# A change to a kernel

A Trainium2 kernel in raw Bass. Each change is traced through the code before it is run; then its result is given, and at the end why.

## The inputs

From the reference program:

~~~python
D_MODEL = 1024
BATCH = 1
SEQ = 1024
DEPTH = 1
DEC_BATCH = 1
DEC_SEQ = 64
PAST_LEN = 256
CHUNK = 64
HEAD_DIM = 64
QBLOCK = 128
EPS = 1e-6
A_HEADS = 4
B_HEADS = 4
B_KV_HEADS = 2
B_WINDOW = 128
B_PREV_CHUNKS = B_WINDOW // CHUNK
C_HEADS = 4
C_QK_DIM = HEAD_DIM // 2
D_HEADS = 4
D_PREV_CHUNKS = 8
D_BAND = D_PREV_CHUNKS * CHUNK
D_REL_CLIP = 128
T5_BUCKETS = 32
T5_MAX_DIST = 128
T5_HEADS = B_HEADS + C_HEADS
FFN_HIDDEN = -(-8 * D_MODEL // (3 * 256)) * 256
IN_SPLITS = (A_HEADS * HEAD_DIM, A_HEADS * HEAD_DIM, A_HEADS * HEAD_DIM,
             B_HEADS * HEAD_DIM, B_KV_HEADS * HEAD_DIM, B_KV_HEADS * HEAD_DIM,
             C_HEADS * HEAD_DIM, C_HEADS * HEAD_DIM, C_HEADS * HEAD_DIM,
             D_HEADS * HEAD_DIM, D_HEADS * HEAD_DIM, D_HEADS * HEAD_DIM)
IN_WIDTH = sum(IN_SPLITS)
MIX_WIDTH = (A_HEADS + B_HEADS + C_HEADS + D_HEADS) * HEAD_DIM
kernel_name = 'hybrid_stream_encoder_step'
F32 = jnp.float32
_drawn_inputs = setup_inputs
def setup_inputs(seed: int = 0) -> dict:
    key = jax.random.key(seed)
    ks = jax.random.split(key, 20)
    nrm = jax.random.normal
    lb = min(B_WINDOW, PAST_LEN)
    ld = min(D_BAND, PAST_LEN)
    return {
        'x_prompt': nrm(ks[0], (BATCH, SEQ, D_MODEL), F32),
        'x_sample': nrm(ks[1], (DEC_BATCH, DEC_SEQ, D_MODEL), F32),
        'cache_a_kv': nrm(ks[2], (DEPTH, DEC_BATCH, PAST_LEN, 2, A_HEADS, HEAD_DIM), F32),
        'cache_b_kv': nrm(ks[3], (DEPTH, DEC_BATCH, lb, 2, B_KV_HEADS, HEAD_DIM), F32),
        'cache_c_kv': nrm(ks[4], (DEPTH, DEC_BATCH, PAST_LEN, 2, C_HEADS, HEAD_DIM), F32),
        'cache_d_kv': nrm(ks[5], (DEPTH, DEC_BATCH, ld, 2, D_HEADS, HEAD_DIM), F32),
        'norm_attn_g': 1.0 + 0.02 * nrm(ks[6], (DEPTH, D_MODEL), F32),
        'w_in': nrm(ks[7], (DEPTH, D_MODEL, IN_WIDTH), F32) * D_MODEL ** -0.5,
        'w_out': nrm(ks[8], (DEPTH, MIX_WIDTH, D_MODEL), F32) * MIX_WIDTH ** -0.5,
        'b_sinks': 0.5 * nrm(ks[9], (DEPTH, B_HEADS), F32),
        'c_lambda': 0.1 * nrm(ks[10], (DEPTH, 4, C_QK_DIM), F32),
        'c_subln_g': 1.0 + 0.02 * nrm(ks[11], (DEPTH, HEAD_DIM), F32),
        'd_rel_bias': 0.1 * nrm(ks[12], (DEPTH, 2 * D_REL_CLIP + 1, D_HEADS), F32),
        't5_bias': 0.1 * nrm(ks[13], (T5_BUCKETS, T5_HEADS), F32),
        'norm_ffn_g': 1.0 + 0.02 * nrm(ks[14], (DEPTH, D_MODEL), F32),
        'w_gate': nrm(ks[15], (DEPTH, D_MODEL, FFN_HIDDEN), F32) * D_MODEL ** -0.5,
        'w_up': nrm(ks[16], (DEPTH, D_MODEL, FFN_HIDDEN), F32) * D_MODEL ** -0.5,
        'w_down': nrm(ks[17], (DEPTH, FFN_HIDDEN, D_MODEL), F32) * FFN_HIDDEN ** -0.5,
        'final_norm_g': 1.0 + 0.02 * nrm(ks[18], (D_MODEL,), F32),
    }
def setup_inputs(seed=0):
    import zlib
    import numpy as np
    out = dict(_drawn_inputs(seed))
    spreads = {}
    factors = {'norm_attn_g': 2.732,
     'b_sinks': 64.0,
     'c_lambda': 5.618,
     'c_subln_g': 6.926,
     'd_rel_bias': 8.0,
     'norm_ffn_g': 4.244,
     'final_norm_g': 8.433,
     'cache_a_kv': 2.687}
    for name, (base, spread) in spreads.items():
        noise = np.random.default_rng([zlib.crc32(name.encode()), seed]).standard_normal(out[name].shape)
        drawn = base * np.exp(spread * noise) if base else spread * noise
        out[name] = __import__('jax').numpy.asarray(drawn.astype(out[name].dtype))
    for name, factor in factors.items():
        out[name] = (out[name] * factor).astype(out[name].dtype)
    return out
~~~

## The kernel

This version passes the check below. Parts that the changes do not touch are left out, as marked.

~~~python
from contextlib import ExitStack
import numpy as np
import concourse.bass as bass
from concourse import mybir
F32 = mybir.dt.float32
F32R = mybir.dt.float32r
ALU = mybir.AluOpType
ACT = mybir.ActivationFunctionType
AX = mybir.AxisListType.X
P = 128
D_MODEL = 1024
SEQ = 1024
DEC = 64
PAST = 256
ROWS = SEQ + DEC
NT = 9
ND = D_MODEL // P
IN_WIDTH = 2816
NIN = IN_WIDTH // P
FFN = 2816
NF = FFN // P
CHUNKS = [(0, 384), (384, 384), (768, 320)]
EPS = 1e-6
NEG = -1e30
LAM_INIT = 0.2
STRIP = 384
QT = {"A": 0, "B": 6, "C": 10, "D": 16}
KTILE = {"A": 2, "B": 8, "C": 12, "D": 18}
K_TILES = [2, 3, 8, 12, 13, 18, 19]
V_TILES = [4, 5, 9, 14, 15, 20, 21]
KC = {"A": 0, "B": 2, "C": 3, "D": 5}
ROW_OFF = {"A": 0, "B": 256, "C": 384, "D": 640}
KV_W = 896
O_TILES = [0, 1, 6, 7, 10, 11, 16, 17]
REACH = {"A": 99, "B": 1, "C": 99, "D": 4}
SAMPLE = 8
def rows_of(j):
    return P if j < NT - 1 else DEC
# ... lines 39 to 56 left out
    def key_width(self, b):
        return P if b < self.past else self.last_w
def plan_jobs():
    jobs, units = [], []
    for mixer in "ABCD":
        for i in range(NT):
            for head in range(4):
                unit = []
                for part in range(2 if mixer == "C" else 1):
                    jobs.append(Job(len(jobs), mixer, i, head, part))
                    unit.append(jobs[-1])
                units.append(unit)
    return jobs, units
def build(nc, x_prompt, x_sample, cache_a, cache_b, cache_c, cache_d, norm_attn_g, w_in, w_out,
# ... lines 71 to 74 left out
    NJ, NU = len(jobs), len(units)
# ... lines 76 to 79 left out
    def unit_at(r):
        return ends.get(r)
    def block_at(r):
        u = unit_at(r)
        return u if u is not None and units[u][0].head == 3 else None
    T_LAG, PV_LAG, NORM_LAG, OT_LAG = 2, 3, 4, 5
# ... lines 86 to 97 left out
    with ExitStack() as ctx:
        def sem(name):
            return ctx.enter_context(nc.semaphore(name))
        def sb(name, shape, dt=F32, to=None):
            return (to or ctx).enter_context(nc.sbuf_tensor(name, shape, dt))
        acc = ctx.enter_context(nc.psum_tensor("acc", [P, 8 * 512], F32))
        def bank(b, width=512, rows=P, at=0):
            return acc[0:rows, b * 512 + at:b * 512 + at + width]
        ident = sb("ident", [P, P])
# ... lines 107 to 143 left out
        hT = sb("hT", [P, NIN, ROWS], F32, r2)
# ... lines 145 to 167 left out
        bias_early = sb("bias_early", [P, 12, 2 * P], F32, p1)
        p1.close()
        K_SLOTS = 6
# ... lines 171 to 177 left out
        o_rows = sb("o_rows", [P, 2, 256], F32, p3)
        probs_e = sb("probs_e", [P, 2, D_MODEL], F32, p3)
        oT_one = sb("oT_one", [64, 2, P], F32, p3)
        p3.close()
        p4 = ExitStack()
        wo_hi = sb("wo_hi", [P, ND, D_MODEL], F32R, p4)
        p4.close()
        dn_hi = sb("dn_hi", [P, 2, D_MODEL], F32R)
        dn_lo = sb("dn_lo", [P, 2, D_MODEL], F32R)
        ffn_raw = sb("ffn_raw", [P, 6, D_MODEL], F32)
        RAW = [4, 5, 0, 1, 2, 3]
        x_in = [hT[:, 13 + j, 0:D_MODEL] for j in range(NT)]
        xs1 = [hT[:, 9 + s, 0:D_MODEL] for s in range(3)]
        xg1 = [hT[:, (8, 12)[s // 2], 512 * (s % 2):512 * (s % 2) + 512] for s in range(4)]
        select = [hT[:, 1 + c, 0:STRIP] for c in range(4)]
        strips = hT[0:4, 2:5, STRIP:2 * STRIP]
        flip = hT[:, 1, STRIP:STRIP + P]
        table = hT[:, 1, 512:544].rearrange("p (c h) -> p c h", c=4)
        hankel = [hT[:, 5 + g, 0:D_MODEL] for g in range(3)]
        SELECT_ROWS = (32, P, P, 1)
        prob_slot = [hT[:, 9, 0:D_MODEL], probs_x[:], probs_e[:, 0, :], probs_e[:, 1, :]]
        keep_scan = [hT[:, 4, 0:D_MODEL + 1], hT[:, 5, 0:D_MODEL + 1]]
        pt_hi = [hT_r[:, 14 + s, 0:D_MODEL].rearrange("p (b q) -> p b q", q=P) for s in range(2)]
        pt_lo = [hT_r[:, 20 + s, 0:D_MODEL].rearrange("p (b q) -> p b q", q=P) for s in range(2)]
        WO_TILE = [2, 3, 4, 5, 8, 12, 0, 1]
        EARLY_WO = 6
        wo_raw = [hT[:, t, 0:D_MODEL] for t in WO_TILE]
        wo_lo = [hT_r[:, t, 0:D_MODEL] for t in WO_TILE]
        xs2 = hT[:, 10:12, 0:D_MODEL]
        xg2 = hT[:, 9, 0:D_MODEL].rearrange("p (s n) -> p s n", s=2)
        consts_in = sem("consts_in")
        x_loaded = [sem(f"x_loaded{j}") for j in range(NT)]
        ident_ready = sem("ident_ready")
        consts_ready = sem("consts_ready")
        sq_done = sem("sq_done")
        ms_done = sem("ms_done")
        rstd_ready = sem("rstd_ready")
        xs_ready = sem("xs_ready")
        xt_ready = sem("xt_ready")
# ... lines 217 to 222 left out
        proj_ready = sem("proj_ready")
        proj_copied = sem("proj_copied")
# ... lines 225 to 230 left out
        hankel_in = sem("hankel_in")
        flipped = sem("flipped")
# ... lines 233 to 240 left out
        bias_copied = sem("bias_copied")
# ... lines 242 to 304 left out
        def x_dram(j):
            return xp[j] if j < NT - 1 else xsm
# ... lines 307 to 318 left out
        def kv_target(m, j):
            if j == NT - 1:
                t = kv_sample[m]
                return t[t.shape[0] - DEC:t.shape[0]]
            t = kv_prompt[m]
            at = j * P - (SEQ - t.shape[0])
            return t[at:at + P] if at >= 0 else None
        N_KROW = [sum(kv_target(m, j) is not None for m in "ABCD") for j in range(NT)]
        block = ctx.enter_context(nc.Block())
        N_CACHE = 7
        prep = []
        n_eng = {"act": 0, "dve": 0}
        def add_prep(kind, info, engine):
            prep.append((kind, info, engine, n_eng[engine]))
            n_eng[engine] += 1
        def add_rows(kind, tiles):
            for j in range(NT):
                add_prep(kind, (j, 0, tiles[:4]), "act")
                add_prep(kind, (j, 4, tiles[4:]), "dve")
# ... lines 338 to 340 left out
        V_PREP = len(prep)
        add_rows("v", V_TILES)
        def wait_prep(eng, n):
            _, _, engine, index = prep[n]
            eng.wait_ge(prep_act if engine == "act" else prep_dve, index + 1)
        def copy_prep(eng, copy, n, kind, info, done):
            eng.wait_ge(prep_ready, n + 1)
            if kind == "c":
                b, lo, hi = info
                copy(kT_cache[:, lo:hi, b * P:(b + 1) * P],
                     bank(n % 4, P * (hi - lo)).rearrange("p (k n) -> p k n", n=P)).then_inc(done, 1)
                return
            j, at, tiles = info
# ... lines 354 to 356 left out
            dst = k_rows[0:rows, j % K_SLOTS] if kind == "k" else v_rows[0:rows, j]
            copy(dst[:, at * P:at * P + w], bank(n % 4, w, rows)).then_inc(done, 1)
        def qk_parts(m):
            t, k, c = QT[m], KTILE[m], KC[m]
            def cut(at, to):
                cols = slice(at, to)
                parts = [(hT[:, t + i, cols], q_hi[:, i, cols], hT_r[:, t + i, cols]) for i in range(2)]
                if m == "B":
                    return parts + [(hT[:, k, cols], k_hi[:, 0, cols], hT_r[:, k, cols]),
                                    (kT_swap[:, cols], k_hi[:, 1, cols], kT_swap_r[:, cols])]
                return parts + [(hT[:, k + i, cols], k_hi[:, i, cols], hT_r[:, k + i, cols]) for i in range(2)]
# ... lines 368 to 372 left out
        def v_parts(m):
            w, at = width[m], ROW_OFF[m]
            old = slice(1, 2) if m == "B" else slice(0, 2)
            new = [(v_rows[:, x:y, at:at + w], v_hi[:, x:y, 0:w], v_rows_r[:, x:y, at:at + w])
                   for x, y in ((0, EARLY_BLOCKS), (EARLY_BLOCKS, 5), (5, NT - 1))]
            return new + [
                    (v_rows[0:DEC, NT - 1, at:at + w], v_hi[0:DEC, NT - 1, 0:w], v_rows_r[0:DEC, NT - 1, at:at + w]),
                    (v_cache[:, old, at:at + w], v_hi[:, NT + old.start:NT + 2, 0:w], v_cache_r[:, old, at:at + w])]
        OUT_SPLITS = [("o", e, c) for e in range(2) for c in range(3)] + [("o", e, 0) for e in range(2, ND)]
        OUT_SPLITS += [("w", e, None) for e in range(ND)]
        OUT_SPLITS += [("o", e, c) for c in (1, 2) for e in range(2, ND)]
        CHUNK_SPLITS = [12, 18, 24]
        EARLY_BLOCKS = 2
        EARLY_ROWS = EARLY_BLOCKS * P
        QK_PARTS, QK_EARLY = 10, 4
        V_PARTS, V_EARLY = 5, 1
        V_ROUND = 2
# ... lines 390 to 404 left out
        def wait_weights(eng, u):
            mixer = units[u][0].mixer
            if mixer == "A":
                eng.wait_ge(weights_ready, u + 1)
            elif mixer == "C":
                eng.wait_ge(combined, u + 1 - first_unit["C"])
            else:
                eng.wait_ge(exp_done, units[u][-1].n + 1)
# ... lines 413 to 418 left out
        def slot_free(eng, n):
            if n >= 4:
                eng.wait_ge(batch_ready, last_batch_of_unit[unit_of[n - 4]] + 1)
        @block.sync
        def _(sp):
            def load_x(j):
                sp.dma_start(x_in[j][0:rows_of(j)], x_dram(j)).then_inc(x_loaded[j], 16)
            def load_win(s):
                sp.dma_start(win_raw[:, s], win_v[:, :, s * P:(s + 1) * P]).then_inc(win_loaded[s], 16)
            load_x(0)
            sp.dma_start(gain_attn[:], norm_attn_g.rearrange("l (d p) -> p (l d)", p=P),
                         allow_slow_non_contiguous=True).then_inc(consts_in, 16)
            load_x(1)
            load_x(2)
            sp.dma_start(table[0:32, 0], t5_bias).then_inc(select_in, 16)
            rel = d_rel_bias.rearrange("l r h -> (l r) h")
            for c, n in ((0, P), (1, P), (2, 1)):
                sp.dma_start(table[0:n, 1 + c, 0:4], rel[c * P:c * P + n]).then_inc(select_in, 16)
            for c, n in enumerate(SELECT_ROWS):
                sp.dma_start(select[c][0:n], bias_select[c, 0:n]).then_inc(select_in, 16)
            load_win(0)
            for j in range(3, NT):
                load_x(j)
            load_win(1)
            sp.dma_start(gain_ffn[:], norm_ffn_g.rearrange("l (d p) -> p (l d)", p=P),
                         allow_slow_non_contiguous=True).then_inc(consts_in, 16)
            sp.dma_start(sinks[:], bass.AP(b_sinks.tensor, 0, [[0, P], [1, 4]])).then_inc(consts_in, 16)
            sp.dma_start(subln[:], bass.AP(c_subln_g.tensor, 0, [[0, P], [1, 64]])).then_inc(consts_in, 16)
            sp.dma_start(lam_in[:], bass.AP(c_lambda.tensor, 0, [[0, P], [1, 128]])).then_inc(consts_in, 16)
            sp.wait_ge(strip_copied, 3)
            sp.dma_start(strips_dram, strips).then_inc(strips_out, 16)
            sp.wait_ge(strips_out, 16)
            for g in range(3):
                sp.dma_start(hankel[g].rearrange("p (h n) -> p h n", h=4),
                             bass.AP(strips_dram.tensor, g * STRIP, [[1, P], [3 * STRIP, 4], [1, 2 * P]]))\
                    .then_inc(hankel_in, 16)
            def cached(which, kv, done):
                for m in "ABCD":
                    for b in range(2):
                        if m == "B" and b == 0:
                            continue
                        rows = cache_v[m][0:P] if m == "B" else cache_v[m][b * P:(b + 1) * P]
                        at = ROW_OFF[m]
                        sp.dma_start(which[:, b, at:at + width[m]], rows[:, kv]).then_inc(done, 16)
            cached(k_cache, 0, cache_in)
            for m in "BD":
# ... lines 465 to 481 left out
            for m in "ABCD":
# ... lines 483 to 489 left out
                if m == "A":
                    cached(v_cache, 1, vcache_in)
                    for a, b in ((0, 64), (64, 0)):
                        sp.dma_start(kT_swap[a:a + 64, 0:ROWS], hT[b:b + 64, KTILE["B"], :]).then_inc(swap_in, 16)
                        sp.dma_start(kT_swap[a:a + 64, ROWS:ROWS + P], kT_cache[b:b + 64, KC["B"], P:2 * P])\
                            .then_inc(swap_in, 16)
# ... lines 496 to 507 left out
            def load_ffn(i, s):
                if s < 4:
                    src = (wg_v, wu_v)[s % 2][:, :, bass.ds((i * 2 + s // 2) * P, P)]
                    dst = ffn_raw[:, RAW[s]].rearrange("p (d n) -> p d n", n=P)
                else:
                    src = wd_v[bass.ds((i * 2 + (s - 4)) * P, P), :]
                    dst = ffn_raw[:, RAW[s]]
                sp.dma_start(dst, src).then_inc(raw_loaded[s], 16)
            for s in range(2):
                load_ffn(0, s)
# ... lines 518 to 539 left out
        def _(pe):
            def split_product(out, a_hi, a_lo, b_hi, b_lo, first, last):
                pe.matmul(out, a_hi, b_hi, start=first, stop=False)
                pe.matmul(out, a_hi, b_lo, start=False, stop=False)
                return pe.matmul(out, a_lo, b_hi, start=False, stop=last)
            def turn_x(xs, ready, used, done, base):
                def tile(j):
                    n = rows_of(j)
                    pe.wait_ge(ready, j + 1)
                    for half in range(2):
                        t = 2 * j + half
                        if t >= 4:
                            pe.wait_ge(used, t - 3)
                        for q in range(4):
                            d = 4 * half + q
                            mm = pe.transpose(bank(base + t % 4, n, at=q * P),
                                              xs(j)[0:n, d * P:(d + 1) * P], ident[0:n, 0:n])
                        mm.then_inc(done, 1)
                return tile
            pe.wait_ge(ident_ready, 2)
            first_turn = turn_x(lambda j: xs1[j % 3], xs_ready, xg_ready, xt_ready, 0)
            def project(u_done, s, first, chunks=range(3)):
                pe.wait_ge(win_split, u_done + (s + 1))
                for c in chunks:
                    at, n = CHUNKS[c]
                    if first and s == 0:
                        pe.wait_ge(xlo_ready, (6, 12, 18)[c])
                    if not (first and s == 0):
                        pe.wait_ge(proj_copied, u_done * 3 + (3 * s + c - 2))
                    out = bank(4 + c, n)
                    for d in range(ND):
                        mm = split_product(out, win_hi[:, s, d], win_lo[:, s, d],
                                           xhi[:, d, at:at + n], xlo[:, d, at:at + n], d == 0, d == ND - 1)
                    mm.then_inc(proj_ready, 1)
            def strip(g):
                if g:
                    pe.wait_ge(strip_copied, g)
                for c in ((0,), (0,), (1, 2, 3))[g]:
                    n = SELECT_ROWS[c]
                    mm = pe.matmul(bank(7, STRIP, 4), table[0:n, c, (0, 4, 0)[g]:(4, 8, 4)[g]], select[c][0:n],
                                   start=c < 2, stop=c in (0, 3))
                mm.then_inc(strip_ready, 1)
            def flip_bias(k):
                if k:
                    pe.wait_ge(bias_copied, k)
                pe.matmul(bank(7), flip, hankel[k // 2][:, 512 * (k % 2):512 * (k % 2) + 512],
                          start=True, stop=True).then_inc(flipped, 1)
            for j in range(3):
                first_turn(j)
            pe.wait_ge(select_in, 16 * 8)
            strip(0)
            first_turn(3)
            strip(1)
            project(0, 0, True, [0])
            first_turn(4)
            strip(2)
            first_turn(5)
            first_turn(6)
            project(0, 0, True, [1])
            pe.wait_ge(flip_ready, 2)
            pe.wait_ge(hankel_in, 48)
            flip_bias(0)
            first_turn(7)
            flip_bias(1)
            first_turn(8)
            flip_bias(2)
            project(0, 0, True, [2])
            for k in range(3, 6):
                flip_bias(k)
            project(0, 1, True)
            with pe.Fori(1, NIN // 2) as i:
                for s in range(2):
                    project(i * 2, s, False)
            pe.wait_ge(proj_copied, 3 * NIN)
            for n, (kind, info, _, _) in enumerate(prep):
                if n >= 4:
                    wait_prep(pe, n - 4)
                if kind in "kv":
                    j, _, tiles = info
                    for t, tile in enumerate(tiles):
                        mm = pe.transpose(bank(n % 4, P, rows_of(j), t * P),
                                          hT[:, tile, j * P:j * P + rows_of(j)], ident[:])
                else:
                    b, lo, hi = info
# ... lines 624 to 696 left out
            def turn_value(u):
                n = units[u][0].rows
                pe.wait_ge(oT_copied, u + 1)
                pe.transpose(bank(6 + u % 2, 64, n, 256), oT_one[:, u % 2, 0:n], ident[0:64, 0:64])\
                    .then_inc(oT_turned, 1)
            def turn_out(u):
                job = units[u][0]
                n = batches[("o", u)]
                pe.wait_ge(out_done, u + 1)
                pe.wait_ge(batch_copied, n - 1)
                for t in range(2):
                    mm = pe.transpose(bank(4 + n % 2, job.rows, at=t * P),
                                      o_rows[0:job.rows, (u // 4) % 2, t * P:(t + 1) * P],
                                      ident[0:job.rows, 0:job.rows])
                mm.then_inc(batch_ready, 1)
# ... lines 712 to 777 left out
        def batch_parts(u, b):
            job, n = units[u][0], batches[("p", u, b)]
            lo, hi = 4 * b, min(4 * b + 4, job.blocks)
            src = bank(4 + n % 2).rearrange("p (t q) -> p t q", q=P)
            if job.i != SAMPLE:
                return [(src[:, 0:hi - lo], (slice(None), slice(lo, hi)))]
            parts = [(src[:, 0:hi - 1 - lo, 0:DEC], (slice(None), slice(lo, hi - 1), slice(0, DEC)))]
            return parts + [(src[0:DEC, hi - 1 - lo, 0:DEC], (slice(0, DEC), hi - 1, slice(0, DEC)))]
        @block.scalar
        def _(act):
            def square(j, src, junk, col, done):
                n = rows_of(j)
                act.activation(junk[0:n], src[0:n], ACT.Square, accum_out=sumsq[0:n, col:col + 1])\
                    .then_inc(done, 1)
            def high_part(t, src, dst, ready, done):
                act.wait_ge(ready, t + 1)
                n = rows_of(t // 2)
                half = t % 2
                j = t // 2
                act.copy(dst[:, 4 * half:4 * half + 4, j * P:j * P + n],
                         src.rearrange("p (q n) -> p q n", n=P)[:, :, 0:n]).then_inc(done, 1)
            def copy_bias(k):
                act.wait_ge(flipped, k + 1)
                act.copy(bias_early[:, 2 * k:2 * k + 2], bank(7).rearrange("p (h n) -> p h n", n=2 * P))\
                    .then_inc(bias_copied, 1)
            for j in range(NT + 1):
                if j < NT:
                    act.wait_ge(x_loaded[j], 16)
                    if j >= 3:
                        act.wait_ge(xt_ready, 2 * (j - 2))
                    square(j, x_in[j], xs1[j % 3], j, sq_done)
                if j:
                    for t in (2 * j - 2, 2 * j - 1):
                        high_part(t, xg1[t % 4], xhi, xg_ready, xhi_ready)
                if j >= 7:
                    copy_bias(j - 7)
            def copy_proj(u, s):
                for c, (at, n) in enumerate(CHUNKS):
                    act.wait_ge(proj_ready, u * 3 + (c + 1))
                    act.activation(hT[:, bass.ds(u, 1), at:at + n], bank(4 + c, n).rearrange("p (o n) -> p o n", o=1),
                                   ACT.Identity, scale=evac_scale[:, bass.ds(u, 1)]).then_inc(proj_copied, 1)
            act.wait_ge(consts_ready, 2)
            copy_proj(0, 0)
            for k in range(3, 6):
                copy_bias(k)
            with act.Fori(1, NIN) as u:
                copy_proj(u, 0)
            act.wait_ge(lam_step, 2)
            act.activation(lam[:, 2:4], lam[:, 0:2], ACT.Exp).then_inc(lam_exp, 1)
            for n, (kind, info, engine, _) in enumerate(prep):
                if engine == "act":
                    copy_prep(act, act.copy, n, kind, info, prep_act)
            def probabilities(job):
                slot_free(act, job.n)
                w, n = job.width, job.rows
                src = acc[0:n, 2 * (job.n % 2) * 512:2 * (job.n % 2) * 512 + w]
                dst = prob_slot[job.n % 4][0:n, 0:w]
                if job.mixer == "A":
                    act.wait_ge(scores_ready, job.n + 1)
                    act.activation(dst, src, ACT.Sigmoid).then_inc(exp_done, 1)
                else:
                    if job.mixer == "B":
# ... lines 840 to 845 left out
            def high_qk(m, at, to):
                if at == 0:
                    if m != "A":
                        act.wait_ge(scores_ready, first_job[m])
                    if m == "B":
                        act.wait_ge(swap_in, 64)
                for src, high, _ in qk_parts(m)[at:to]:
                    act.copy(high, src).then_inc(qk_hi_ready, 1)
            def high_v(m, at, to):
                if at == 0:
                    if m != "A":
                        act.wait_ge(pv_done, first_unit[m])
                    act.wait_ge(vrow_out[m], 16 * sum(kv_target(m, j) is not None for j in range(NT)))
                    act.wait_ge(vcache_in, 16 * N_CACHE)
                for src, high, _ in v_parts(m)[at:to]:
                    act.copy(high, src).then_inc(v_hi_ready, 1)
            act.wait_ge(prep_dve, n_eng["dve"])
            act.wait_ge(bias_moved, 1)
            for slot in range(K_SLOTS):
                act.wait_ge(krow_out[slot], 16 * sum(N_KROW[slot::K_SLOTS]))
            for r in range(rounds):
# ... lines 867 to 869 left out
                if u is not None:
                    n = units[u][0].rows
                    act.wait_ge(pv_done, u + 1)
                    if u >= 2:
                        act.wait_ge(oT_turned, u - 1)
                    act.copy(oT_one[:, u % 2, 0:n], bank(6 + u % 2, n, 64)).then_inc(oT_copied, 1)
                if r < NJ and jobs[r].mixer == "A":
                    probabilities(jobs[r])
# ... lines 878 to 890 left out
            for kind, e, c in OUT_SPLITS:
                if kind == "o":
                    at, n = CHUNKS[c]
                    act.copy(ohi[:, e, at:at + n], hT[:, O_TILES[e], at:at + n]).then_inc(o_hi_ready, 1)
                else:
                    act.wait_ge(wo_loaded[e], 16)
                    act.copy(wo_hi[:, e], wo_raw[e]).then_inc(wo_hi_ready, 1)
            for j in range(NT + 1):
                if j < NT:
# ... lines 900 to 906 left out
            def ffn(i, first, last):
                for q in range(6):
                    at, n = CHUNKS[q % 3]
                    act.wait_ge(gu_ready, i * 6 + (q + 1))
                    if not (first and q < 2):
                        act.wait_ge(prod_done, i * 6 + (q - 1))
                    act.activation(silu[:, q % 2, 0:n], bank(2 * (q % 2), n), ACT.Silu).then_inc(silu_done, 1)
                    act.wait_ge(prod_done, i * 6 + (q + 1))
                    if not first:
                        act.wait_ge(down_ready, i * 18)
                    act.copy(h_hi[:, q // 3, at:at + n], prod[:, q % 2, 0:n]).then_inc(h_hi_ready, 1)
            act.wait_ge(xlo2_ready, 2 * NT)
            ffn(0, True, False)
            with act.Fori(1, NF // 2) as i:
                ffn(i, False, False)
            for j in range(NT):
                act.wait_ge(y_added, 18 * (NF // 2 - 1) + 2 * j + 2)
                if j:
                    act.wait_ge(sq3_done, j)
                square(j, x1[:, j], sq_junk, 2 * NT + j, sq3_done)
        @block.vector
        def _(dve):
            steps = [0]
            def step(ins):
                steps[0] += 1
                ins.then_inc(vec_step, 1)
                dve.wait_ge(vec_step, steps[0])
            def scale_rows(j, src, dst, ready, col, done):
                n = rows_of(j)
                dve.wait_ge(ready, j + 1)
                dve.tensor_scalar(dst[0:n], src[0:n], rstd[0:n, col:col + 1], None, ALU.mult).then_inc(done, 1)
            def gain(t, base, gains, dst, slots, ready, lo_ready, done):
                n, half = rows_of(t // 2), t % 2
                dve.wait_ge(ready, t + 1)
                if t >= slots:
                    dve.wait_ge(lo_ready, t - slots + 1)
                src = bank(base + t % 4).rearrange("p (q n) -> p q n", n=P)[:, :, 0:n]
                g = gains[:, 4 * half:4 * half + 4].rearrange("p (q o) -> p q o", o=1).to_broadcast([P, 4, n])
                dve.tensor_tensor(dst.rearrange("p (q n) -> p q n", n=P)[:, :, 0:n], src, g, ALU.mult)\
                    .then_inc(done, 1)
            def split_raw(raw, hi, lo, hi_sem, hi_count, done):
                dve.tensor_copy(hi, raw).then_inc(hi_sem, 1)
                dve.wait_ge(hi_sem, hi_count)
                dve.tensor_tensor(lo, raw, hi.bitcast(F32), ALU.subtract).then_inc(done, 1)
            dve.memset(evac_scale[:], 1.0).then_inc(consts_ready, 1)
            dve.wait_ge(consts_ready, 1)
# ... lines 953 to 955 left out
            def copy_strip(g):
                dve.wait_ge(strip_ready, g + 1)
                src = bank(7, STRIP, 4)
                if g == 0:
                    dve.tensor_scalar(strips[:, g], src, -1.0, None, ALU.mult).then_inc(strip_copied, 1)
                    return
                step(dve.tensor_copy(c_var[0:4, g:g + 1], bank(7, 1, 4)))
                dve.tensor_scalar(strips[:, g], src, c_var[0:4, g:g + 1], -1.0, ALU.subtract, ALU.mult)\
                    .then_inc(strip_copied, 1)
            def split_win(u, s, first):
                dve.wait_ge(win_loaded[s], (u - s) * 8 + 16)
                if not first:
                    dve.wait_ge(proj_ready, u * 3 - 3)
                split_raw(win_raw[:, s], win_hi[:, s], win_lo[:, s], win_hi_ready, u + 1, win_split)
            for j in range(NT + 1):
                if j < NT:
                    scale_rows(j, x_in[j], xs1[j % 3], rstd_ready, j, xs_ready)
                if j:
                    for t in (2 * j - 2, 2 * j - 1):
                        gain(t, 0, gain_attn, xg1[t % 4], 4, xt_ready, xlo_ready, xg_ready)
                if j in (3, 4, 5):
                    copy_strip(j - 3)
                if j in (2, 6):
                    split_win(j // 4, j // 4, True)
            with dve.Fori(1, NIN // 2) as i:
                for s in range(2):
                    split_win(i * 2 + s, s, False)
            dve.wait_ge(consts_in, 80)
            for k in range(2):
# ... lines 985 to 1018 left out
            def scan(job):
                n, w = job.rows, job.width
                dve.wait_ge(keep_masked, job.n + 1)
                if job.n >= 2:
                    dve.wait_ge(weights_ready, job.n - 1)
                k = prob_slot[job.n % 4][0:n, 0:w]
                out = keep_scan[job.n % 2][0:n, D_MODEL - w:D_MODEL]
                dve.tensor_tensor_scan(out[:, ::-1], k[:, ::-1], k[:, ::-1], 1.0, ALU.mult, ALU.bypass)\
                    .then_inc(keep_scanned, 1)
            def combine(u):
                a, b = units[u]
                n = a.rows
                dve.wait_ge(exp_done, b.n + 1)
                step(dve.reciprocal(row_inv[0:n, a.n:b.n + 1], row_sum[0:n, a.n:b.n + 1]))
                step(dve.tensor_scalar(row_inv[0:n, b.n:b.n + 1], row_inv[0:n, b.n:b.n + 1],
                                       row_sum[0:n, a.n:a.n + 1], lam[0:n, 5:6], ALU.mult, ALU.mult))
                e0 = prob_slot[a.n % 4][0:n, 0:a.width]
                e1 = prob_slot[b.n % 4][0:n, 0:a.width]
                dve.scalar_tensor_tensor(e0, e1, row_inv[0:n, b.n:b.n + 1], e0, ALU.mult, ALU.add)\
                    .then_inc(combined, 1)
            def output(u):
# ... lines 1040 to 1045 left out
                if job.mixer == "A":
                    dve.wait_ge(oT_turned, u + 1)
                    dve.tensor_copy(dst, src).then_inc(out_done, 1)
                    return
                if job.mixer in "BD":
# ... lines 1051 to 1053 left out
                if job.mixer in "BD":
                    dve.tensor_scalar(dst, src, inv, None, ALU.mult).then_inc(out_done, 1)
                    return
                step(dve.tensor_scalar(dst, src, inv, None, ALU.mult))
# ... lines 1058 to 1064 left out
            def sq_small(n):
                return hT[0:n, 9, D_MODEL:D_MODEL + 64]
            def low_qk(m, at, to):
                for i, (src, high, low) in enumerate(qk_parts(m)[at:to], at):
                    dve.wait_ge(qk_hi_ready, QK_PARTS * "ABCD".index(m) + i + 1)
                    dve.tensor_tensor(low, src, high.bitcast(F32), ALU.subtract).then_inc(qk_split, 1)
            def low_v(m, at, to):
                for i, (src, high, low) in enumerate(v_parts(m)[at:to], at):
                    dve.wait_ge(v_hi_ready, V_PARTS * "ABCD".index(m) + i + 1)
                    dve.tensor_tensor(low, src, high.bitcast(F32), ALU.subtract).then_inc(v_split, 1)
# ... lines 1075 to 1112 left out
            def split_gu(i, s):
                dve.wait_ge(raw_loaded[s], i * 16 + 16)
                split_raw(ffn_raw[:, RAW[s]].rearrange("p (d n) -> p d n", n=P), gu_hi[:, s], gu_lo[:, s],
                          gu_hi_ready, i * 4 + (s + 1), gu_split)
            def split_dn(i, s):
                dve.wait_ge(raw_loaded[4 + s], i * 16 + 16)
                split_raw(ffn_raw[:, RAW[4 + s]], dn_hi[:, s], dn_lo[:, s], dn_hi_ready, i * 2 + (s + 1), dn_split)
            for j in range(NT + 1):
                if j < NT:
                    n = rows_of(j)
                    dve.wait_ge(x1_loaded[j], 16)
                    for half in range(2):
# ... lines 1125 to 1129 left out
                        part = x1[0:n, j, 512 * half:512 * half + 512]
                        dve.tensor_tensor(part, bank(t % 4, 512, n), part, ALU.add).then_inc(x1_added, 1)
                    scale_rows(j, x1[:, j], xs2[:, j % 2], rstd2_ready, NT + j, xs2_ready)
                if j:
                    for t in (2 * j - 2, 2 * j - 1):
                        gain(t, 4, gain_ffn, xg2[:, t % 2], 2, xt2_ready, xlo2_ready, xg2_ready)
            def final(j):
                n = rows_of(j)
                dve.wait_ge(rstd3_ready, j + 1)
                if j == 0:
                    dve.wait_ge(gain_fin_in, 16)
                if j >= 2:
                    dve.wait_ge(y_stored[j % 2], 16 * (j // 2))
                dve.scalar_tensor_tensor(y_out[0:n, j % 2], x1[0:n, j], rstd[0:n, 2 * NT + j:2 * NT + j + 1],
                                         gain_fin[0:n], ALU.mult, ALU.mult).then_inc(y_ready, 1)
            def ffn(i, first, last):
# ... lines 1146 to 1158 left out
                for j in range(NT):
                    n = rows_of(j)
                    for half in range(2):
# ... lines 1162 to 1165 left out
                        part = x1[0:n, j, 512 * half:512 * half + 512]
                        dve.tensor_tensor(part, bank(4 + m % 4, 512, n), part, ALU.add).then_inc(y_added, 1)
                    if j in (1, 3) and not last:
                        split_gu(i + 1, 2 + j // 2)
# ... lines 1170 to 1184 left out
        def _(pool):
# ... lines 1186 to 1190 left out
            pool.wait_ge(ident_ready, 3)
            pool.memset(flip, 0.0).then_inc(flip_ready, 1)
            pool.wait_ge(flip_ready, 1)
            pool.affine_select(out=flip, in_=flip, compare_op=ALU.not_equal, fill=1.0, base=1 - P,
                               pattern=[[1, P]], channel_multiplier=1).then_inc(flip_ready, 1)
            def inverse_root(j, base, sq, ms, done):
                n = rows_of(j)
                c = slice(base + j, base + j + 1)
                pool.wait_ge(sq, j + 1)
                pool.tensor_scalar(meansq[0:n, c], sumsq[0:n, c], 1.0 / D_MODEL, EPS, ALU.mult, ALU.add)\
                    .then_inc(ms, 1)
                pool.wait_ge(ms, j + 1)
                pool.tensor_tensor(rstd[0:n, c], meansq[0:n, c], minus_half[0:n, 0:1], ALU.pow).then_inc(done, 1)
            def low_part(t, src, hi, lo, hi_ready, done):
                n, half, j = rows_of(t // 2), t % 2, t // 2
                pool.wait_ge(hi_ready, t + 1)
                to = (slice(None), slice(4 * half, 4 * half + 4), slice(j * P, j * P + n))
                pool.tensor_tensor(lo[to], src.rearrange("p (q n) -> p q n", n=P)[:, :, 0:n],
                                   hi[to].bitcast(F32), ALU.subtract).then_inc(done, 1)
            for j in range(NT + 1):
                if j < NT:
                    inverse_root(j, 0, sq_done, ms_done, rstd_ready)
                if j:
                    for t in (2 * j - 2, 2 * j - 1):
                        low_part(t, xg1[t % 4], xhi, xlo, xhi_ready, xlo_ready)
            pool.wait_ge(bias_copied, 6)
            pool.wait_ge(proj_ready, 3 * NIN)
            pool.tensor_copy(bias[:], bias_early[:]).then_inc(bias_moved, 1)
            pool.wait_ge(bias_moved, 1)
            pool.memset(bias[0:64, :, P + 64:2 * P], -NEG).then_inc(bias_ready, 1)
            pool.memset(bias[64:P, 0:4, 0:64], -NEG).then_inc(bias_ready, 1)
            pool.wait_ge(bias_ready, 2)
            for r in range(rounds):
                if r < NJ and jobs[r].mixer == "A":
                    job = jobs[r]
                    n = job.rows
# ... lines 1227 to 1230 left out
                if 1 <= r <= NJ and jobs[r - 1].mixer == "A":
# ... lines 1232 to 1235 left out
                    pool.tensor_tensor(prob_slot[(r - 1) % 4][0:n, 0:w], scan[:, D_MODEL - w + 1:D_MODEL + 1],
                                       scan[:, D_MODEL - w:D_MODEL], ALU.subtract).then_inc(weights_ready, 1)
            for u, unit in enumerate(units):
                if unit[0].mixer == "C":
# ... lines 1240 to 1254 left out
def t5_buckets(rel):
    n = np.abs(rel)
    f = np.float32
    large = 8 + (np.log(np.maximum(n, 1).astype(f) / f(8)) / f(np.log(16.0)) * f(8)).astype(np.int32)
    return (rel > 0) * 16 + np.where(n < 8, n, np.minimum(large, 15))
def selection():
    rel = np.arange(STRIP - 1) - 255
    out = np.zeros((4, 128, STRIP), np.float32)
    cols = np.arange(STRIP - 1)
    out[0, t5_buckets(rel), cols] = 1.0
    row = np.clip(-rel, -128, 128) + 128
    out[1 + row // 128, row % 128, cols] = 1.0
    return out
_INS = ['x_prompt', 'x_sample', 'cache_a_kv', 'cache_b_kv', 'cache_c_kv', 'cache_d_kv', 'norm_attn_g', 'w_in',
        'w_out', 'b_sinks', 'c_lambda', 'c_subln_g', 'd_rel_bias', 't5_bias', 'norm_ffn_g', 'w_gate', 'w_up',
        'w_down', 'final_norm_g']
_OUTS = [(1, 1024, 1024), (1, 64, 1024), (1, 1, 1024, 2, 4, 64), (1, 1, 128, 2, 2, 64), (1, 1, 1024, 2, 4, 64),
         (1, 1, 512, 2, 4, 64), (1, 1, 64, 2, 4, 64), (1, 1, 128, 2, 2, 64), (1, 1, 64, 2, 4, 64),
         (1, 1, 256, 2, 4, 64)]
def kernel(**inputs):
# ... lines 1275 to 1280 left out
    for name in _INS:
        a = _np.ascontiguousarray(inputs[name])
        arrays[f"in_{name}_dram"] = a
        args.append(nc.dram_tensor(f"in_{name}_dram", a.shape, _mybir.dt.from_np(a.dtype), kind="ExternalInput").ap())
    a = selection()
    arrays["in_select_dram"] = a
    args.append(nc.dram_tensor("in_select_dram", a.shape, _mybir.dt.from_np(a.dtype), kind="ExternalInput").ap())
    args.append(nc.dram_tensor("strips_dram", (4, 3, STRIP), _mybir.dt.float32, kind="Internal").ap())
    for i, shape in enumerate(_OUTS):
        args.append(nc.dram_tensor(f"out_{i}_dram", shape, _mybir.dt.float32, kind="ExternalOutput").ap())
# ... lines 1291 to 1294 left out
~~~

## The check

Each version is built for the chip and then run in the instruction-level simulator with its race detector on. The run must end, and the outputs must be finite and agree with the reference within bounds. A version can fail by a data race, a semaphore race, a deadlock, NaN or inf, wrong values, a read of memory that it has not written, or a refusal by the build. The simulator fills memory that was never written with NaN and refuses most reads of bytes that still belong to an earlier tile.

## Change 1, to the kernel above

~~~diff
--- before.py
+++ after.py
@@ -189,12 +189,14 @@
         x_in = [hT[:, 13 + j, 0:D_MODEL] for j in range(NT)]
         xs1 = [hT[:, 9 + s, 0:D_MODEL] for s in range(3)]
         xg1 = [hT[:, (8, 12)[s // 2], 512 * (s % 2):512 * (s % 2) + 512] for s in range(4)]
-        select = [hT[:, 1 + c, 0:STRIP] for c in range(4)]
-        strips = hT[0:4, 2:5, STRIP:2 * STRIP]
-        flip = hT[:, 1, STRIP:STRIP + P]
-        table = hT[:, 1, 512:544].rearrange("p (c h) -> p c h", c=4)
+        squares = hT[:, 0, 0:D_MODEL]
+        select = [hT[:, 2 + c // 2, STRIP * (c % 2):STRIP * (c % 2) + STRIP] for c in range(4)]
+        strips = hT[0:4, 4:6].rearrange("h t n -> h (t n)")[:, 0:3 * STRIP].rearrange("h (g n) -> h g n", g=3)
+        flip = hT[:, 3, 2 * STRIP:2 * STRIP + P]
+        table = hT[:, 3, 896:928].rearrange("p (c h) -> p c h", c=4)
         hankel = [hT[:, 5 + g, 0:D_MODEL] for g in range(3)]
         SELECT_ROWS = (32, P, P, 1)
+        FLIP_BANK = (7, 0, 1, 2, 3, 7)
         prob_slot = [hT[:, 9, 0:D_MODEL], probs_x[:], probs_e[:, 0, :], probs_e[:, 1, :]]
         keep_scan = [hT[:, 4, 0:D_MODEL + 1], hT[:, 5, 0:D_MODEL + 1]]
         pt_hi = [hT_r[:, 14 + s, 0:D_MODEL].rearrange("p (b q) -> p b q", q=P) for s in range(2)]
@@ -580,9 +582,9 @@
                                    start=c < 2, stop=c in (0, 3))
                 mm.then_inc(strip_ready, 1)
             def flip_bias(k):
-                if k:
-                    pe.wait_ge(bias_copied, k)
-                pe.matmul(bank(7), flip, hankel[k // 2][:, 512 * (k % 2):512 * (k % 2) + 512],
+                if k == 5:
+                    pe.wait_ge(bias_copied, 1)
+                pe.matmul(bank(FLIP_BANK[k]), flip, hankel[k // 2][:, 512 * (k % 2):512 * (k % 2) + 512],
                           start=True, stop=True).then_inc(flipped, 1)
             for j in range(3):
                 first_turn(j)
@@ -596,17 +598,14 @@
             first_turn(5)
             first_turn(6)
             project(0, 0, True, [1])
+            first_turn(7)
+            first_turn(8)
+            project(0, 0, True, [2])
+            project(0, 1, True)
             pe.wait_ge(flip_ready, 2)
             pe.wait_ge(hankel_in, 48)
-            flip_bias(0)
-            first_turn(7)
-            flip_bias(1)
-            first_turn(8)
-            flip_bias(2)
-            project(0, 0, True, [2])
-            for k in range(3, 6):
+            for k in range(6):
                 flip_bias(k)
-            project(0, 1, True)
             with pe.Fori(1, NIN // 2) as i:
                 for s in range(2):
                     project(i * 2, s, False)
@@ -798,19 +797,17 @@
                          src.rearrange("p (q n) -> p q n", n=P)[:, :, 0:n]).then_inc(done, 1)
             def copy_bias(k):
                 act.wait_ge(flipped, k + 1)
-                act.copy(bias_early[:, 2 * k:2 * k + 2], bank(7).rearrange("p (h n) -> p h n", n=2 * P))\
+                act.copy(bias_early[:, 2 * k:2 * k + 2], bank(FLIP_BANK[k]).rearrange("p (h n) -> p h n", n=2 * P))\
                     .then_inc(bias_copied, 1)
-            for j in range(NT + 1):
+            for j in range(NT + 2):
                 if j < NT:
                     act.wait_ge(x_loaded[j], 16)
-                    if j >= 3:
-                        act.wait_ge(xt_ready, 2 * (j - 2))
-                    square(j, x_in[j], xs1[j % 3], j, sq_done)
-                if j:
-                    for t in (2 * j - 2, 2 * j - 1):
+                    if j:
+                        act.wait_ge(sq_done, j)
+                    square(j, x_in[j], squares, j, sq_done)
+                if j >= 2:
+                    for t in (2 * j - 4, 2 * j - 3):
                         high_part(t, xg1[t % 4], xhi, xg_ready, xhi_ready)
-                if j >= 7:
-                    copy_bias(j - 7)
             def copy_proj(u, s):
                 for c, (at, n) in enumerate(CHUNKS):
                     act.wait_ge(proj_ready, u * 3 + (c + 1))
@@ -818,9 +815,10 @@
                                    ACT.Identity, scale=evac_scale[:, bass.ds(u, 1)]).then_inc(proj_copied, 1)
             act.wait_ge(consts_ready, 2)
             copy_proj(0, 0)
-            for k in range(3, 6):
+            copy_proj(1, 0)
+            for k in range(6):
                 copy_bias(k)
-            with act.Fori(1, NIN) as u:
+            with act.Fori(2, NIN) as u:
                 copy_proj(u, 0)
             act.wait_ge(lam_step, 2)
             act.activation(lam[:, 2:4], lam[:, 0:2], ACT.Exp).then_inc(lam_exp, 1)
@@ -931,8 +929,10 @@
                 steps[0] += 1
                 ins.then_inc(vec_step, 1)
                 dve.wait_ge(vec_step, steps[0])
-            def scale_rows(j, src, dst, ready, col, done):
+            def scale_rows(j, src, dst, ready, col, done, turned=None):
                 n = rows_of(j)
+                if turned is not None and j >= 3:
+                    dve.wait_ge(turned, 2 * (j - 2))
                 dve.wait_ge(ready, j + 1)
                 dve.tensor_scalar(dst[0:n], src[0:n], rstd[0:n, col:col + 1], None, ALU.mult).then_inc(done, 1)
             def gain(t, base, gains, dst, slots, ready, lo_ready, done):
@@ -969,7 +969,7 @@
                 split_raw(win_raw[:, s], win_hi[:, s], win_lo[:, s], win_hi_ready, u + 1, win_split)
             for j in range(NT + 1):
                 if j < NT:
-                    scale_rows(j, x_in[j], xs1[j % 3], rstd_ready, j, xs_ready)
+                    scale_rows(j, x_in[j], xs1[j % 3], rstd_ready, j, xs_ready, xt_ready)
                 if j:
                     for t in (2 * j - 2, 2 * j - 1):
                         gain(t, 0, gain_attn, xg1[t % 4], 4, xt_ready, xlo_ready, xg_ready)
@@ -1207,11 +1207,11 @@
                 to = (slice(None), slice(4 * half, 4 * half + 4), slice(j * P, j * P + n))
                 pool.tensor_tensor(lo[to], src.rearrange("p (q n) -> p q n", n=P)[:, :, 0:n],
                                    hi[to].bitcast(F32), ALU.subtract).then_inc(done, 1)
-            for j in range(NT + 1):
+            for j in range(NT + 2):
                 if j < NT:
                     inverse_root(j, 0, sq_done, ms_done, rstd_ready)
-                if j:
-                    for t in (2 * j - 2, 2 * j - 1):
+                if j >= 2:
+                    for t in (2 * j - 4, 2 * j - 3):
                         low_part(t, xg1[t % 4], xhi, xlo, xhi_ready, xlo_ready)
             pool.wait_ge(bias_copied, 6)
             pool.wait_ge(proj_ready, 3 * NIN)
~~~

### Trace

**1. Hunks in diff order.**
- Layout: adds `squares` (tile 0 of `hT`). Moves `select` to tiles 2-3, `strips` to tiles 4-5, and `flip` and `table` to tile 3. Adds `FLIP_BANK`.
- PE `flip_bias`: banks 7,0,1,2,3,7; only k=5 waits, on `bias_copied` 1.
- PE order: all six flips come after `project(0, 1, True)`.
- ACT `copy_bias` reads the matching bank. Its loop is NT+2 trips, squares go to `squares`, high parts lag by two.
- ACT: `copy_proj(1, 0)` before six bias copies, then Fori(2, NIN).
- DVE `scale_rows`: new wait on `xt_ready`.
- Pool: `low_part` lags by two, NT+2 trips.

**2. Do the moved views overlap?** Row length is 1088.
- Tile 2 holds select 0 (0:384) and select 1 (384:768).
- Tile 3 holds select 2 (0:384), select 3 (384:768), flip (768:896) and table (896:928). All are disjoint.
- `strips` flattens two full tiles, so the merge is contiguous. It takes 1152 elements: all of tile 4 and columns 0:64 of tile 5, on partitions 0-3.

Tile 5 is also `hankel[0]`. The sync queue has `sp.wait_ge(strip_copied, 3)`, then the DMA out, then `sp.wait_ge(strips_out, 16)`, then the hankel loads. 16 is the full DMA increment, so the strip bytes are read before hankel overwrites them. Strip g=2 is flat 768:1152 and crosses the tile edge as one run along each partition, which is legal.

**3. Who else writes tiles 0 to 7 early?** `x_in` is 13-21, `xs1` 9-11, `xg1` 8 and 12. Tile 1 now has no early user, so `copy_proj(1, 0)` meets nothing there. Tile 0 has only `squares` before `copy_proj(0, 0)`.

**4. Are the writes of `squares` ordered?** Between squares, `act.wait_ge(sq_done, j)` orders trip j behind trip j-1. For square 8 against `copy_proj(0, 0)`, `proj_ready` 1 alone needs only `xlo_ready` 6. ACT trip 10, however, runs high part 17, which waits `xg_ready` 18. That comes from gain 17, behind `xt_ready` 18, behind `xs_ready` 9, behind `rstd_ready` 9, behind Pool's wait for `sq_done` 9. The chain closes it.

**5. Is `xs1` reuse still guarded?** The old guard was ACT's removed wait. Now `scale_rows` waits `turned, 2 * (j - 2)`. For j=3 it is 2: tile 0's two transposed halves. For j=6 it is 8, tile 3. For j=8 it is 12, tile 5. Each frees exactly slot j%3. The second call, for `xs2`, leaves `turned=None` and is unchanged.

**6. Is `xg1` reuse intact?** Gain t waits `xlo_ready` t-3, so low part t-4 is complete, and that waited for high part t-4. Both readers are done despite the lag.

**7. Can the longer lag deadlock?** At DVE trip j, gain 2j-1 needs `xlo_ready` 2j-4, given by low part 2j-5 in Pool trip j-1. That needs ACT trip j-1 and gain 2j-5, from DVE trip j-2. All are earlier. Real numbers:
- PE `project(..., [0])` needs `xlo_ready` 6: Pool trip 4, ACT trip 4, `xg_ready` 6 from DVE trip 3. Gains 4 and 5 need turn 2, already issued, and `xlo_ready` 2 from Pool trip 2. Weight split 0 is in DVE trip 2.
- `project(..., [1])` needs 12: Pool trip 7, ACT trip 7, gain 11 in DVE trip 6, needing turn 5, which precedes it on PE. Square 7 needs only its load and `sq_done` 7, from ACT's own square 6. `strip(2)` needs `strip_copied` 2 from DVE trip 4, whose gains need turn 3.
- `project(..., [2])` needs 18: Pool and ACT trip 10, gain 17 in DVE trip 9, turn 8 already issued. Gain 17 needs `xlo_ready` 14, Pool trip 8.

No cycle appears.

**8. The projection handshake.** `project(0, 1, True)` waits `proj_copied` 1, 2, 3, all from `copy_proj(0, 0)`, which follows the ACT loop and needs no flip. ACT then runs `copy_proj(1, 0)`, waiting `proj_ready` 4, 5, 6, which PE gives before any flip. ACT then takes the biases; PE is at the flips. `flip_bias(5)` waits `bias_copied` 1, whose copy needs `flipped` 1. The PE loop's first project has u_done=2 and waits `proj_copied` 4. ACT's Fori begins at u=2 with `proj_ready` 7. The total remains 66.

**9. Are banks 0-3 free for flips 1-4?** They last held turns 16, 17, 14 and 15. PE passed `xlo_ready` 18 before `project(..., [2])`, which follows every gain's completion, so DVE has finished reading. Bank 7 for flip 0: `hankel_in` 48 follows `strip_copied` 3. Flip 5 reuses bank 7 only after bias copy 0. The Trainium skill's PSUM page makes two engines in one bank and quadrant a collision. Here ACT reads a bank only after `flipped` k+1, while PE writes another bank of 0-3, 7 after the wait, or 4-6 for projections. Prep transposes in banks 0-3 start after `proj_copied` 66, which follows all bias copies on ACT; the same page's bank rule is thus respected, and each copy has completed by the counts: ACT's queue is strict FIFO and PE meets the 66 many copies later.

**10. Do later projections overwrite live tables?** Tile 2 is written after `proj_ready` 7, when the strip matmuls are long finished. Tile 3 (`flip`) and tiles 5-7 (`hankel`) are written after ACT has met `flipped` 6, since `copy_bias(5)` precedes the Fori. Tile 4's DMA read ended at `strips_out`, behind `hankel_in`, behind `flipped`. Closed.

**11. First reads.** `table` and `select` are covered by `select_in` 128, eight DMAs. `flip` is covered by `flip_ready` 2. `strips` is fully written by three copies. Pool's `bias_copied` 6 still precedes its read of `bias_early`. Each count changed has one incrementing engine in order, so no wait can be met by a different increment. The omitted part of `copy_prep` and other left-out lines are untouched by the diff.

**12. Weighing.** The riskiest new access is PE writing flip biases to banks 0-3 without a per-flip wait. `pe.wait_ge(xlo_ready, (6, 12, 18)[c])` with 18 closes it against DVE's gains. Next is the strip tail in tile 5, closed by `sp.wait_ge(strips_out, 16)`. No fault was found; the forecast is a pass.

Verdict before the run: it passes the check (chance of passing: 88 in 100).

### Result

The version passed the check.

## Why change 1 passed

A near version failed with a data race:

~~~text
RaceCondition: Single-core race (core 0)
READ(hT) without proper synchronization with prior op WRITE(hT) which is Activation instruction #32, but this READ is only synchronized with Activation instructions through #30.
Prior Instruction I-6742 : ACT Activation wait:S[proj_ready]>=5 out=[dt.float32@hT_set+1472:[[23936, 128], [1, 384]]] in=[dt.float32@acc_set+2560:[[4096, 128], [1, 384]], 0, dt.float32@evac_scale_set+1:[[22, 128], [1, 1]], 0] func=ActivationFunctionType.Identity  update:S[proj_copied]++1
[cut]
~~~

From that version to this one:

~~~diff
--- before.py
+++ after.py
@@ -191,8 +191,8 @@
         xg1 = [hT[:, (8, 12)[s // 2], 512 * (s % 2):512 * (s % 2) + 512] for s in range(4)]
         squares = hT[:, 0, 0:D_MODEL]
-        select = [hT[:, 1 + c, 0:STRIP] for c in range(4)]
-        strips = hT[0:4, 2:5, STRIP:2 * STRIP]
-        flip = hT[:, 1, STRIP:STRIP + P]
-        table = hT[:, 1, 512:544].rearrange("p (c h) -> p c h", c=4)
+        select = [hT[:, 2 + c // 2, STRIP * (c % 2):STRIP * (c % 2) + STRIP] for c in range(4)]
+        strips = hT[0:4, 4:6].rearrange("h t n -> h (t n)")[:, 0:3 * STRIP].rearrange("h (g n) -> h g n", g=3)
+        flip = hT[:, 3, 2 * STRIP:2 * STRIP + P]
+        table = hT[:, 3, 896:928].rearrange("p (c h) -> p c h", c=4)
         hankel = [hT[:, 5 + g, 0:D_MODEL] for g in range(3)]
         SELECT_ROWS = (32, P, P, 1)
~~~

The easiest place to break was `flip`. This version issues all six flips after `project(0, 1, True)`, and ACT runs `copy_proj(1, 0)` before any `copy_bias`. That copy writes tile 1 of `hT`.

The near version kept `flip = hT[:, 1, STRIP:STRIP + P]`, columns 384:512 of tile 1. Its message names an ACT write at `hT_set+1472` of 384 elements under `proj_ready>=5`. Since 1472 = 1088 + 384, this is chunk 1 of `copy_proj(1, 0)`, on tile 1 columns 384:768. The READ is likely the `flip` operand of a flip matmul: `table` is also in that range, but its strip matmuls came earlier. Before `flip_bias(0)` to `flip_bias(4)` PE waits on no count that covers that copy; only the `bias_copied` wait of `flip_bias(5)` does.

Here `flip = hT[:, 3, 2 * STRIP:2 * STRIP + P]` lies in tile 3. `copy_proj` reaches tile 3 only inside `act.Fori(2, NIN)`, after `copy_bias(5)` has waited for `flipped` 6. Tiles 5 to 7, with `hankel`, are protected in the same way. In the starting kernel tile 1 was safe because `copy_bias(3)` to `copy_bias(5)` ran before `act.Fori(1, NIN)`. The rule comes from the message: a read must be synchronized with the prior write of the same bytes.

On a chip. No chip run of this version is shown, and a pass in the simulator leaves that open.

The trace in hindsight. The forecast was right. Steps 3 and 10 decided it: "Tile 1 now has no early user", and tiles 3 and 5 to 7 are written only after `flipped` 6.

Step 12 ranked the flip banks and the strip tail highest; the near run shows that the sharper risk was the tile written by `copy_proj(1, 0)`, which step 3 closed in one clause.

The result agrees with the no-cycle finding of step 7, the bank reuse of step 9 and the `xs1` guard of step 5, for the simulator only. No step rested on left-out lines.

To carry over. When an evacuation copy is moved ahead of late readers of scratch laid over its destination, list the tiles that copy writes and check that no live table is among them until the readers' semaphore has been waited on.
